# A change to a kernel

A Trainium2 kernel in raw Bass. Each change is traced through the code before it is run; then its result is given, and at the end why.

## The inputs

From the reference program:

~~~python
D_MODEL = 1024
BATCH = 1
SEQ = 1024
DEPTH = 1
DEC_BATCH = 1
DEC_SEQ = 2048
PAST_LEN = 128
D_MIX = D_MODEL
SSD_WIDTH = D_MIX // 2
SSD_HEADDIM = 64
SSD_HEADS = SSD_WIDTH // SSD_HEADDIM
SSD_GROUPS = 2
SSD_STATE = 128
SSD_CONV = 5
SSD_CHUNK = 128
SSD_CONV_CH = SSD_WIDTH + 2 * SSD_GROUPS * SSD_STATE
S5_WIDTH = D_MIX - SSD_WIDTH
S5_GROUP_CH = 16
S5_GROUPS = S5_WIDTH // S5_GROUP_CH
S5_STATE = 64
S5_MIN_DECAY = 1e-4
IN_COLS = SSD_WIDTH + SSD_CONV_CH + 2 * SSD_HEADS + S5_WIDTH
N_EXPERTS = 16
N_EXPERT_GROUPS = 4
EXPERTS_PER_GROUP = N_EXPERTS // N_EXPERT_GROUPS
TOP_K = 2
D_EXPERT = D_MODEL // 2
MOE_BLOCK = 128
DEEPNORM_ALPHA = (2 * DEPTH) ** 0.25
DEEPNORM_BETA = (8 * DEPTH) ** -0.25
LN_EPS = 1e-5
RMS_EPS = 1e-5
kernel_name = 'hymba_ssd_s5_deepnorm_moe_encoder'
~~~

The reference program's inputs, by name, type and shape:

~~~text
x_prompt: float32 [1, 1024, 1024]
x_sample: float32 [1, 2048, 1024]
c_prompt: float32 [1, 1024]
c_sample: float32 [1, 1024]
w_ada: float32 [1, 1024, 6144]
b_ada: float32 [1, 6144]
w_in: float32 [1, 1024, 2064]
conv_w: float32 [1, 5, 1024]
conv_b: float32 [1, 1024]
ssd_a_log: float32 [1, 2, 8]
ssd_dt_bias: float32 [1, 2, 8]
ssd_d: float32 [1, 8]
ssd_norm_w: float32 [1, 512]
s5_lam_re: float32 [1, 2, 32, 64]
s5_lam_im: float32 [1, 2, 32, 64]
s5_log_step: float32 [1, 2, 32]
s5_b_re: float32 [1, 32, 64, 16]
s5_b_im: float32 [1, 32, 64, 16]
s5_c_re: float32 [1, 2, 32, 16, 64]
s5_c_im: float32 [1, 2, 32, 16, 64]
s5_d: float32 [1, 512]
s5_w_glu: float32 [1, 512, 512]
s5_b_glu: float32 [1, 512]
w_out: float32 [1, 1024, 1024]
ln1_g: float32 [1, 1024]
ln1_b: float32 [1, 1024]
ln2_g: float32 [1, 1024]
ln2_b: float32 [1, 1024]
w_router: float32 [1024, 16]
b_router: float32 [16]
w_gate: float32 [1, 16, 1024, 512]
w_up: float32 [1, 16, 1024, 512]
w_down: float32 [1, 16, 512, 1024]
~~~

## The kernel

This version passes the check below. Parts that the changes do not touch are left out, as marked.

~~~python
from contextlib import ExitStack
import numpy as np
import concourse.bass as bass
from concourse import mybir
F32 = mybir.dt.float32
I32 = mybir.dt.int32
ALU = mybir.AluOpType
ACT = mybir.ActivationFunctionType
AX = mybir.AxisListType
P = 128
D = 1024
SAMPLE, PROMPT = 2048, 1024
TOK = SAMPLE + PROMPT
KT = D // P
WIDE = 512
NWIDE = TOK // WIDE
WIDE_SAMPLE = SAMPLE // WIDE
TPW = WIDE // P
NT = TOK // P
# ... lines 20 to 22 left out
SSD = 512
HEADS, HD = 8, 64
STATE = 128
# ... lines 26 to 33 left out
C_S, C_P = SAMPLE // T5, PROMPT // T5
C_ALL = C_S + C_P
HALF = T5 * CH5 // P
SPK = T5 // HALF
NE, NG, EPG, DE = 16, 4, 4, 512
STREAMS, BLK = 2, 64
SQ = 32
QUADS = P // SQ
NBLK = -(-(2 * TOK // BLK + NE - 1) // STREAMS)
# ... lines 43 to 64 left out
    def __init__(self, eng, sem, turn=None, per_turn=0, before=0):
        self.eng, self.sem, self.turn, self.per_turn, self.n, self.before = eng, sem, turn, per_turn, 0, before
# ... lines 67 to 69 left out
    def wait(self, back=0):
# ... lines 71 to 91 left out
def adapt(nc, C, S, c_all, w_ada, b_ada, mod, kinds, load_first, on_vector):
    lo, hi = kinds.start * D, kinds.stop * D
    N = hi - lo
# ... lines 95 to 97 left out
    BUFS = 4
    w = w_ada.rearrange("(p k) n -> p k n", p=P)
    with ExitStack() as ctx:
        sb = lambda n, s: ctx.enter_context(nc.sbuf_tensor(f"ada{lo}_{n}", s, F32))
        ct, cs = sb("ct", [P, 2, KT]), sb("cs", [P, KT, 2])
        wt = sb("wt", [P, BUFS, KS, N])
        rows, bias = sb("rows", [2, N]), sb("bias", [2, N])
        c_in, b_in, act_c, mm, kept, added, out = (S(n) for n in ("c_in", "b_in", "act_c", "mm", "kept", "added", "out"))
# ... lines 106 to 149 left out
def project(nc, C, S, A, zs, u, xb, bc, powers_dram):
    CO = CT
    OUTS = CT + 2 * TPW
    RING = 4
    XB = SSD // P + 2
# ... lines 155 to 161 left out
    with ExitStack() as ctx:
        sb = lambda n, s: ctx.enter_context(nc.sbuf_tensor("pro_" + n, s, F32))
        w = C.w_in
        xt = sb("xt", [P, TPW, D])
        ht = sb("ht", [P, 2, KT, WIDE])
# ... lines 167 to 172 left out
        rows = sb("rows", [P, TPW * XB * P])
# ... lines 174 to 203 left out
        with nc.Block() as block:
# ... lines 205 to 332 left out
            def _(pe):
                def modulations():
# ... lines 335 to 348 left out
                    for k in range(4):
                        tr = pe.transpose(mod_bank[:, k * P:(k + 1) * P], ada_rows[:, k::4], C.ident[:])
                    tr.then_inc(mod_turned, 1)
                def turn(m, k):
                    if k == 0:
                        pe.wait_ge(x_here, m * 16 + 16)
                        if m >= 3:
                            pe.wait_ge(unit_kept, (m - 2) * UNITS)
                    pe.wait_ge(h_ready, m * KT + max(k - 1, 0))
                    for a in range(TPW):
                        tr = pe.transpose(turned[k % 2][:, a * P:(a + 1) * P], xt[:, a, k::KT], C.ident[:])
                    tr.then_inc(transposed, 1)
# ... lines 361 to 374 left out
                def unit(m, e):
                    n = m * UNITS + e
                    pe.wait_ge(activated, m * CT + min(XB, 4 + 2 * e))
                    pe.wait_ge(h_ready, min(m + 3, NWIDE) * KT)
                    pe.wait_ge(unit_kept, max(n - 1, 0))
                    for i in range(4):
                        a, c = divmod(e * 4 + i, XB)
                        tr = pe.transpose(turned[e % 2][:, i * P:(i + 1) * P], out[:, m % 2, c, a * P:(a + 1) * P], C.ident[:])
                    tr.then_inc(unit_mm, 1)
# ... lines 384 to 386 left out
                for m in range(NWIDE):
                    j = m % 2
                    pe.wait_ge(h_ready, (m + 1) * KT)
# ... lines 390 to 415 left out
            def _(act):
                def keep_dt(m):
                    act.wait_ge(dt_mm, m + 1)
                    act.wait_ge(dt_back, m)
                    act.activation(part[:], dt_bank[:, :], ACT.Copy).then_inc(dt_part, 1)
                def evict(m, o):
                    bank = ring[o % RING][:, :]
                    act.wait_ge(product, m * OUTS + o + 1)
                    if o < CO:
# ... lines 425 to 428 left out
                        act.activation(raw[:, o, HALO:HALO + WIDE], bank, ACT.Copy).then_inc(evicted, 1)
                    else:
                        q = m * 2 * TPW + o - CO
                        act.wait_ge(stored[q % RING], q // RING * 16)
                        act.activation(stage[:, q % RING, :], bank, ACT.Silu if o < CO + TPW else ACT.Copy).then_inc(evicted, 1)
                def activate(m, c):
# ... lines 435 to 441 left out
                    act.activation(out[:, m % 2, c, :], acc[:, n % 2, :], ACT.Silu, bias=cb[:, c:c + 1]).then_inc(activated, 1)
                def keep_unit(m, e):
                    act.wait_ge(unit_mm, m * UNITS + e + 1)
                    act.wait_ge(rows_stored, m * 16)
                    act.activation(rows[:, e * WIDE:(e + 1) * WIDE], turned[e % 2][:, :], ACT.Copy).then_inc(unit_kept, 1)
                act.dma_start(ada_bias, A["b_ada"][:, 0:2 * D]).then_inc(bias_here, 16)
# ... lines 448 to 451 left out
                act.wait_ge(ada_mm, KT)
                act.activation(ada_rows, ada_bank[:, :], ACT.Copy).then_inc(ada_kept, 1)
                act.wait_ge(mod_turned, 1)
                for j, to in enumerate((shift, shift, scale, scale)):
                    act.activation(to[:, :, j % 2 * 4:j % 2 * 4 + 4],
                                   mod_bank[:, :].rearrange("p (k c) -> p k c", k=4)[:, :, j * DT32:j * DT32 + 2].rearrange("p k s -> p s k"),
                                   ACT.Identity, bias=float(to is scale)).then_inc(mod_ready, 1)
                act.wait_ge(mod_ready, 4)
                for k in range(KT):
                    act.wait_ge(transposed, k + 1)
                    act.activation(ht[:, 0, k, :], turned[k % 2][:, :], ACT.Identity, scale=scale[:, 0, k:k + 1],
                                   bias=shift[:, 0, k:k + 1]).then_inc(h_ready, 1)
# ... lines 464 to 478 left out
def back_and_states(nc, C, S, dt_bias, a_log, xb, u, turned_dram, hb_dram):
    H2 = 2 * HEADS
    BOTH = 2 * T5 * CH5
    QUARTERS, RING = 4, 4
# ... lines 483 to 485 left out
    with ExitStack() as ctx:
        sb = lambda n, s: ctx.enter_context(nc.sbuf_tensor("bas_" + n, s, F32))
        bias, alog, decay = sb("bias", [P, H2]), sb("alog", [P, H2]), sb("decay", [P, H2])
        v, w_dt, to_end = (sb(n, [P, NT, H2]) for n in ("v", "w_dt", "to_end"))
        rows, xw = sb("rows", [P, 2, SSD + 2 * STATE]), sb("xw", [P, 2, SSD])
# ... lines 491 to 499 left out
        here, soft, expd, summed, decayed = (S(n) for n in ("here", "soft", "expd", "summed", "decayed"))
# ... lines 501 to 517 left out
        with nc.Block() as block:
            @block.sync
            def _(sp):
# ... lines 521 to 527 left out
                def load_rows(i):
# ... lines 529 to 531 left out
                    sp.dma_start(rows[:, i % 2, :], xb[c * P:(c + 1) * P, :]).then_inc(rows_here[i % 2], 16)
# ... lines 533 to 542 left out
                sp.dma_start(bias[:], dt_bias.to_broadcast([P, H2])).then_inc(here, 16)
# ... lines 544 to 558 left out
            def _(pool):
# ... lines 560 to 569 left out
                def chunk(i, j):
# ... lines 571 to 576 left out
                    pool.tensor_tensor(by_head(xw[:, j, :]), by_head(rows[:, j, 0:SSD]), wide(C.dt_to_end[:, c, bwd]), ALU.mult).then_inc(weighted, 1)
# ... lines 578 to 634 left out
            def _(act):
# ... lines 636 to 641 left out
                for n, to in enumerate((C.from_start[:, :, fwd], to_end[:, :, fwd], C.whole[:, :, fwd],
                                        C.from_start[:, :, bwd], to_end[:, :, bwd], C.whole[:, :, bwd])):
                    act.wait_ge(summed, n // 2 * 2 + 2)
# ... lines 645 to 654 left out
                def pair(m, j):
# ... lines 656 to 659 left out
                    for s, (at, n) in enumerate(((0, C_S), (C_S, C_P))):
                        act.activation(ut[:, j, :, :, at:at + n].rearrange("p g k c -> p (g k) c"),
                                       ub[s][:, 0:4 * n].rearrange("p (a c) -> p a c", c=n), ACT.Copy).then_inc(ut_ready, 1)
# ... lines 663 to 665 left out
                    for r in range(2):
                        act.activation(w[:, j, r].rearrange("p k d n -> p (k d n)"), wb[r][:, :], ACT.Copy).then_inc(w_ready, 1)
# ... lines 668 to 670 left out
            def _(pe):
                def turn_u(m, j):
# ... lines 673 to 675 left out
                    for g in range(2):
                        for k in range(HALF):
                            n = g * HALF + k
                            pe.transpose(ub[0][:, n * C_S:(n + 1) * C_S], ps[:, j, n * P:(n + 1) * P], C.ident[0:C_S, 0:C_S])
                            tr = pe.transpose(ub[1][:, n * C_P:(n + 1) * C_P], pp[:, j, n * P:(n + 1) * P], C.ident[0:C_P, 0:C_P])
                    tr.then_inc(turned, 1)
                def turn_weights(m, j):
                    pe.wait_ge(dve_made, (m + 1) * PRE)
                    pe.wait_ge(w_ready, m * 2)
                    for r in range(2):
                        for k in range(HALF):
                            for d in range(2):
                                n = k * 2 + d
                                tr = pe.transpose(wb[r][:, n * P:(n + 1) * P], pre[:, j, r, d, k * P:(k + 1) * P], C.ident[:])
                    tr.then_inc(turned_w, 1)
# ... lines 691 to 720 left out
                for n, (mask, heads) in enumerate(((C.le, fwd), (C.gt, fwd), (C.ones, fwd), (C.ge, bwd), (C.lt, bwd), (C.ones, bwd))):
                    pe.matmul(decay_sums[n], mask[:], C.adt[:, :, heads], start=True, stop=True).then_inc(summed, 1)
# ... lines 723 to 725 left out
def scan_forward(nc, C, S, xb, bc, zs, hb_dram, d_skip, y_ssd):
    with ExitStack() as ctx:
        sb = lambda n, s: ctx.enter_context(nc.sbuf_tensor("fwd_" + n, s, F32))
        h_fore, hb = sb("h_fore", [P, 4, SSD]), sb("hb", [P, 2, SSD])
        rows, chan, z = sb("rows", [P, 2, SSD + 2 * STATE]), sb("chan", [P, 2, 4, P]), sb("z", [P, 2, SSD])
# ... lines 731 to 742 left out
        weighted, mixed, off_read, carried, summed, normed = (
# ... lines 744 to 759 left out
        with nc.Block() as block:
            @block.sync
            def _(sp):
                def load(m, j, later=True):
# ... lines 764 to 766 left out
                    sp.dma_start(rows[:, j, :], xb[piece(m), :]).then_inc(rows_here[j], 16)
                    sp.dma_start(chan[:, j], bc[:, :, piece(m)].rearrange("c p n -> p c n")).then_inc(chan_here[j], 16)
                    after = m + 1 + seq_of(m, NT_SAMPLE)
                    sp.dma_start(hb[:, j, :], flat_h(hb_dram[one(after if isinstance(m, int) else sp.snap(after))])).then_inc(hb_here[j], 16)
                    if later:
                        sp.wait_ge(summed, (m - 1) * 2)
# ... lines 773 to 813 left out
            def _(pe):
# ... lines 815 to 848 left out
                def within(m, j, first=False):
                    pe.wait_ge(skipped, m + 1)
                    if not first:
                        pe.wait_ge(summed, m * 2)
# ... lines 853 to 870 left out
            def _(act):
# ... lines 872 to 877 left out
                def squares(m, j):
                    act.wait_ge(summed, (m + 1) * 2)
                    if later(m):
                        act.wait_ge(rooted, m * 2 - 2)
                    act.activation(square[:], y[:, j, :], ACT.Square, accum_out=total[:, j:j + 1]).then_inc(squared, 1)
# ... lines 883 to 891 left out
                def scale(m, j):
                    act.wait_ge(rooted, (m + 1) * 2)
                    act.nop(nofuse=True)
                    act.activation(y[:, j, :], y[:, j, :], ACT.Copy, scale=root[:, j:j + 1]).then_inc(normed, 1)
# ... lines 896 to 928 left out
            def _(dve):
# ... lines 930 to 959 left out
                def add_self(m, j):
# ... lines 961 to 964 left out
                    dve.tensor_tensor(y[:, j, :], off[:, j, :], self_y[:, :], ALU.add).then_inc(summed, 1)
# ... lines 966 to 968 left out
                def gate(m, j):
                    dve.wait_ge(z_here[j], m // 2 * 16 + 16)
                    dve.wait_ge(summed, m * 2 + 1)
                    dve.tensor_tensor(y[:, j, :], y[:, j, :], z[:, j, :], ALU.mult).then_inc(summed, 1)
# ... lines 973 to 990 left out
def s5_tables(C, S, room, lam_re, lam_im, log_step, b_re, b_im, d_skip):
    PD = PAIRS * 2
    taken = 0
# ... lines 994 to 1071 left out
        for of, out, by_k in ((A["x"], A["sin"], 0.0), (A["p"], A["cos"], 1.0)):
# ... lines 1073 to 1094 left out
        C.powers_made = steps.n
# ... lines 1096 to 1188 left out
def s5_outputs(nc, C, S, turned_dram, kernels, c_re, c_im, yg):
    BUFS = 3
# ... lines 1191 to 1193 left out
    LAGS = 2 * T5 - 1
    STORED_AT = (PAIRS // 2, PAIRS * 3 // 4, PAIRS)
    with ExitStack() as ctx:
        sb = lambda n, s: ctx.enter_context(nc.sbuf_tensor("out5_" + n, s, F32))
# ... lines 1198 to 1211 left out
        with nc.Block() as block:
            @block.sync
            def _(sp):
                sp.dma_start(c[0][:], c_re).then_inc(c_here, 16)
                sp.dma_start(c[1][:], c_im).then_inc(c_here, 16)
                for m in range(PAIRS):
                    j, own = m % BUFS, m // BUFS * 16 + 16
# ... lines 1219 to 1223 left out
                    sp.wait_ge(lags_stored[j], own)
                    for g in range(2):
                        for k in range(HALF):
                            rows = bass.AP(tensor=kernels.tensor, offset=((j * 2 + g) * CH5 * LAGS * CH5) + k * SPK * CH5,
                                           ap=[[CH5, SPK], [LAGS * CH5, CH5], [1, TC]])
                            sp.dma_start(toe[:, j, g, k, :], rows).then_inc(toe_here[j], 16)
# ... lines 1230 to 1335 left out
            def _(act):
                def store(first, last):
                    act.wait_ge(gelued, 4 * last)
                    cols = slice(first * 2 * CH5, last * 2 * CH5)
                    act.dma_start(yg[0:SAMPLE, cols].rearrange("(c t) n -> c t n", t=T5), ys[:, :, cols]).then_inc(out, 16)
                    act.dma_start(yg[SAMPLE:TOK, cols].rearrange("(c t) n -> c t n", t=T5), yp[:, :, cols]).then_inc(out, 16)
                for m in range(PAIRS):
# ... lines 1343 to 1345 left out
                    for s, (y, n) in enumerate(((ys, C_S), (yp, C_P))):
                        for g in range(2):
                            cols = slice((m * 2 + g) * CH5, (m * 2 + g + 1) * CH5)
# ... lines 1349 to 1353 left out
    eng.dma_start(to, row.to_broadcast([P, row.shape[-1]])).then_inc(sem, 16)
def mix_out(nc, C, S, y_ssd, yg, x, mod, W, v_dram, h_dram):
    TURNS = NWIDE // 2
    KY = SSD // P
    WR = 32
    YG = WIDE // SQ
    with ExitStack() as ctx:
        sb = lambda n, s: ctx.enter_context(nc.sbuf_tensor("mix_" + n, s, F32))
        wg, wo, wr = sb("wg", [P, KY, SSD]), sb("wo", [P, KT, D]), sb("wr", [P, KT, WR])
        norm_w, b_glu = sb("norm_w", [P, KY]), sb("b_glu", [P, KY])
        g1, scale, shift = sb("g1", [P, 2, D]), sb("scale", [P, 2, D]), sb("shift", [P, 2, D])
# ... lines 1365 to 1378 stand in the diff
        LN = 8
        NORM_LOADS = 16 * 6
        with nc.Block() as block:
            @block.sync
            def _(sp):
                def load_y(m):
                    wide = bass.ds(m * WIDE, WIDE) if not isinstance(m, int) else slice(m * WIDE, (m + 1) * WIDE)
                    for to, of, here in ((yb, yg, yb_here), (ya, y_ssd, ya_here)):
                        for b in range(QUADS):
                            own = slice(b * SSD // QUADS, (b + 1) * SSD // QUADS)
                            sp.dma_start(to[b * SQ:(b + 1) * SQ], of[wide, own].rearrange("(g q) n -> q g n", q=SQ)).then_inc(here, 16)
# ... lines 1390 to 1395 stand in the diff
                for s in range(2):
                    for kind, to, here in ((4, scale, scale_here), (2, g1, norm_here), (3, shift, norm_here)):
                        sp.dma_start(to[:, s, :], mod[s:s + 1, kind * D:(kind + 1) * D].to_broadcast([P, D])).then_inc(here, 16)
# ... lines 1399 to 1408 stand in the diff
                        sp.wait_ge(y_turned, m * 2)
                        sp.nop(nofuse=True)
                        load_y(m)
# ... lines 1412 to 1417 stand in the diff
                pool.tensor_tensor(pick[:], C.ident[:, 0:NE], C.ident[:, WR:WR + NE], ALU.add).then_inc(picked, 1)
                for q in (2, 3):
                    pool.wait_ge(picked, q - 1)
                    pool.tensor_tensor(pick[:], pick[:], C.ident[:, q * WR:q * WR + NE], ALU.add).then_inc(picked, 1)
                pool.wait_ge(scale_here, 32)
                pool.tensor_scalar(scale[:], scale[:], 1.0, None, ALU.add).then_inc(one_added, 1)
                pool.wait_ge(one_added, 1)
                pool.wait_ge(norm_here, NORM_LOADS)
                with pool.Fori(0, TURNS) as t:
                    for j in range(2):
                        s = pool.snap(seq_of(t, WIDE_SAMPLE // 2))
                        for a in range(TPW):
                            r = a % 2
                            n = (t * 2 + j) * TPW + a
                            pool.wait_ge(ln, n * LN + 5)
                            pool.nop(nofuse=True)
# ... lines 1434 to 1441 stand in the diff
                            pool.nop(nofuse=True)
                            pool.tensor_tensor(h[:, r, :], v[:, r, :], flat(scale[:, bass.ds(s, 1), :]), ALU.mult).then_inc(h_made, 1)
                            pool.wait_ge(h_made, n * 2 + 1)
                            pool.nop(nofuse=True)
                            pool.tensor_tensor(h[:, r, :], h[:, r, :], flat(shift[:, bass.ds(s, 1), :]), ALU.add).then_inc(h_made, 1)
            @block.vector
            def _(dve):
                squares = lambda y: y[:].rearrange("p g (k i) -> p g k i", i=SQ)
                turned_to = lambda y: y.rearrange("p k (g q) -> p g k q", q=SQ)
                def turn_y(m, j):
                    dve.wait_ge(yb_here, (m + 1) * 16 * QUADS)
                    dve.transpose(turned_to(gt[:]), squares(yb)).then_inc(y_turned, 1)
# ... lines 1454 to 1459 stand in the diff
                        m = dve.snap(t * 2 + j) if not isinstance(t, int) else t * 2 + j
# ... lines 1461 to 1467 stand in the diff
                        dve.wait_ge(norm_here, NORM_LOADS)
                        dve.wait_ge(x_here[j], t * 16 + 16)
                        for a in range(TPW):
                            r = a % 2
                            dve.wait_ge(mixed, m * TPW + a + 1)
                            dve.wait_ge(v_stored[r], m * 32 + a // 2 * 16)
                            dve.wait_ge(h_made, m * 2 * TPW + (a - r) * 2)
                            dve.nop(nofuse=True)
                            banks = C.bank[2 + 2 * r:4 + 2 * r]
                            steps.done(dve.tensor_tensor(v[:, r, 0:WIDE], banks[0][:, :], flat(g1[:, bass.ds(s, 1), 0:WIDE]), ALU.mult))
                            dve.tensor_tensor(v[:, r, WIDE:D], banks[1][:, :], flat(g1[:, bass.ds(s, 1), WIDE:D]), ALU.mult).then_inc(mix_read, 1)
                            dve.wait_ge(mix_read, m * TPW + a + 1)
                            steps.then(dve.scalar_tensor_tensor(out=v[:, r, :], in0=xt[:, j, a, :], scalar=ALPHA, in1=v[:, r, :],
                                                                op0=ALU.mult, op1=ALU.add))
                            for q in range(2):
                                steps.done(dve.bn_stats(stats[:, q, :], v[:, r, q * WIDE:(q + 1) * WIDE]))
# ... lines 1484 to 1502 stand in the diff
                        products(m, j, a, 1, range(0, KT // 2))
                        if of:
                            summed(*of)
                        products(m, j, a, 1, range(KT // 2, KT))
                        if a:
                            turn_h(m, a - 1)
                        elif not first:
                            turn_h(m - 1, TPW - 1)
                    if more:
                        turn_gate(m + 1, 1 - j)
                return wide
            @block.tensor
            def _(pe):
                def turn_gate(m, j):
                    pe.wait_ge(wg_here, 16)
                    pe.wait_ge(y_turned, m * 2 + 1)
                    for c in range(KY):
                        pe.wait_ge(taken, m * KY + c - 1 if not isinstance(m, int) or m * KY + c >= 1 else 0)
                        for k in range(KY):
                            mul = pe.matmul(C.bank[c % 2][:, :], wg[:, k, c * P:(c + 1) * P], gt[:, k, :], start=k == 0, stop=k == KY - 1)
                        mul.then_inc(glu_mm, 1)
                def products(m, j, a, q, of=range(KT)):
                    if a == 0 and q == 0:
                        pe.wait_ge(gated, (m + 1) * KY)
                    if q == 0:
                        pe.wait_ge(mix_read, m * TPW + max(a - 1, 0))
                    for k in of:
                        mul = pe.matmul(C.bank[2 + 2 * (a % 2) + q][:, :], yt[:, j, k, a * P:(a + 1) * P], wo[:, k, q * WIDE:(q + 1) * WIDE],
                                        start=k == 0, stop=k == KT - 1)
# ... lines 1532 to 1560 stand in the diff
                    for j in range(2):
# ... lines 1562 to 1579 stand in the diff
                    n, r = m * TPW + a, a % 2
                    rows = bass.ds(n * P, P) if not isinstance(n, int) else slice(n * P, (n + 1) * P)
                    act.wait_ge(ln, (n + 1) * LN)
                    act.nop(nofuse=True)
                    act.wait_ge(v_stored[r], m * 32 + a // 2 * 16)
                    act.nop(nofuse=True)
                    act.activation(kept_v[:, r, :], v[:, r, :], ACT.Copy, scale=ALPHA).then_inc(v_scaled, 1)
                    act.wait_ge(v_scaled, n + 1)
                    act.nop(nofuse=True)
                    act.dma_start(v_dram[rows, :], kept_v[:, r, :]).then_inc(v_stored[r], 16)
# ... lines 1590 to 1599 stand in the diff
                def summed(m, a):
                    n = m * TPW + a
                    act.wait_ge(routed, n + 1)
                    act.nop(nofuse=True)
                    where = bass.ds(n, 1) if not isinstance(n, int) else slice(n, n + 1)
                    act.activation(flat(C.logits[:, where, :]), C.bank[6][:, P:P + NE], ACT.Copy).then_inc(kept, 1)
                act.dma_start(norm_w[:], W["ssd_norm_w"]).then_inc(gate_here, 16)
                act.dma_start(b_glu[:], W["s5_b_glu"]).then_inc(gate_here, 16)
                act.dma_start(wg[:].rearrange("p k n -> p (k n)"), W["s5_w_glu"]).then_inc(wg_here, 16)
                act.wait_ge(gate_here, 32)
                wide = in_order(turn_gate, products, turn_h, logits, summed)
                turn_gate(0, 0)
                act.wait_ge(wo_here, 16)
                for k in range(KY):
                    act.activation(wo[:, k, :], wo[:, k, :], ACT.Copy, scale=norm_w[:, k:k + 1]).then_inc(wo_ready, 1)
                wide(0, 0, first=True)
                wide(1, 1)
                with act.Fori(1, TURNS - 1) as t:
                    for j in range(2):
# ... lines 1619 to 1629 stand in the diff
    S.clear()
def route(nc, C, S, b_router, w_gate, w_up, w_down):
    with ExitStack() as ctx:
        sb = lambda n, s, dt=F32: ctx.enter_context(nc.sbuf_tensor("rou_" + n, s, dt))
        b = sb("b", [P, NE])
        prob, masked, tie, both = (sb(n, [P, NT, NE]) for n in ("prob", "masked", "tie", "both"))
        first, second = sb("first", [P, NT, NE]), sb("second", [P, NT, NE])
        top, top2, one = sb("top", [P, NT]), sb("top2", [P, NT]), sb("one", [P, NT])
        group, group_tie = sb("group", [P, NT, NG]), sb("group_tie", [P, NT, NG])
        down_i, down = sb("down_i", [P, NE], I32), sb("down", [P, NE])
        base, base_b = sb("base", [P, NT + 1, NE]), sb("base_b", [P, NT + 1, NE])
        filled, filled_i = sb("filled", [P, NE]), sb("filled_i", [P, NE], I32)
        ends_a, ends_b = sb("ends_a", [P, NE]), sb("ends_b", [P, NE])
# ... lines 1643 to 1645 left out
        behind, owner, other, real_expert = sb("behind", [P, BLOCKS, NE]), sb("owner", [P, BLOCKS]), sb("other", [P, BLOCKS]), sb("real_expert", [P, BLOCKS])
# ... lines 1647 to 1651 left out
        SLOTS = 2 * NT // 4
        LOG_BLK = BLK.bit_length() - 1
        is_row, of_block = sb("is_row", [P, 4, SLOTS, P]), sb("of_block", [P, 4, SLOTS, 2, NBLK])
        quad_i, quad, piece = sb("quad_i", [P, 1], I32), sb("quad", [P, 1]), sb("piece", [P, QUADS, NBLK])
        fan = sb("fan", [P, QUADS, P])
# ... lines 1657 to 1659 left out
        with nc.Block() as block:
            @block.sync
            def _(sp):
                sp.dma_start(b[:], b_router.to_broadcast([P, NE])).then_inc(b_here, 16)
                sp.wait_ge(steps_done, C.route_ranked)
                first = [sp.value_load(C.expert[0:1, s, 0:1], min_val=0, max_val=NE - 1) for s in range(STREAMS)]
                for to, of, here in ((C.wg, w_gate, C.wg_here), (C.wu, w_up, C.wu_here), (C.wd, w_down, C.wd_here)):
# ... lines 1667 to 1670 left out
            def _(pool):
                pool.iota(down_i[:], pattern=[[-1, NE]], base=NE, channel_multiplier=0).then_inc(made, 1)
# ... lines 1673 to 1677 left out
                for a in range(QUADS):
                    pool.tensor_copy(fan[:, a, :].rearrange("p (b q) -> p b q", b=QUADS),
                                     C.ident[:, a * SQ:(a + 1) * SQ].unsqueeze(1).to_broadcast([P, QUADS, SQ])).then_inc(fanned, 1)
            @block.vector
            def _(dve):
# ... lines 1683 to 1772 left out
                for q in range(4):
                    own = slice(q * SLOTS, (q + 1) * SLOTS)
# ... lines 1775 to 1805 left out
            def _(pe):
                pe.wait_ge(steps_done, C.route_chosen)
                for n, mask in enumerate((C.lt, C.ones)):
                    pe.matmul(C.bank[n][:, 0:NT * NE].rearrange("p (t e) -> p t e", e=NE), mask[:], both[:], start=True, stop=True).then_inc(counted, 1)
# ... lines 1810 to 1815 left out
                pe.wait_ge(fanned, QUADS)
# ... lines 1817 to 1821 left out
def last_norm(nc, S, ctx, half, v_dram, v_summed, ln_g_row, ln_b_row, out_sample, out_prompt):
    BUFS = 6
# ... lines 1824 to 1827 left out
    sb = lambda n, s: ctx.enter_context(nc.sbuf_tensor("las_" + n, s, F32))
# ... lines 1829 to 1832 left out
        S(n) for n in ("last_w_here", "totalled", "centre_found", "squared", "rooted", "centred", "shifted"))
    v_here, stored = ([S(f"last_{n}{j}") for j in range(BUFS)] for n in ("v_here", "stored"))
    def weights(sp):
        sp.dma_start(ln_g[:], ln_g_row.to_broadcast([P, D])).then_inc(w_here, 16)
        sp.dma_start(ln_b[:], ln_b_row.to_broadcast([P, D])).then_inc(w_here, 16)
# ... lines 1838 to 1854 left out
    def statistics(act):
        def sum_up(n):
            act.wait_ge(v_here[n % BUFS], n // BUFS * 16 + 16)
            act.activation(v[:, n % BUFS, :], v[:, n % BUFS, :], ACT.Copy, accum_out=total[:, n:n + 1]).then_inc(totalled, 1)
        def find_centre(n):
            act.wait_ge(totalled, n + 1)
            act.activation(minus[:, n:n + 1], total[:, n:n + 1], ACT.Copy, scale=-1.0 / D).then_inc(centre_found, 1)
        def squares(n):
            act.wait_ge(centre_found, n + 1)
            act.wait_ge(squared, n)
            act.activation(junk[:], v[:, n % BUFS, :], ACT.Square, bias=minus[:, n:n + 1], accum_out=square[:, n:n + 1]).then_inc(squared, 1)
# ... lines 1866 to 1873 left out
    def roots(pool):
        for q in range(len(GROUPS)):
            of = slice(first_of[q], first_of[q + 1])
            pool.wait_ge(squared, first_of[q + 1])
            pool.tensor_scalar(root[:, of], square[:, of], 1.0 / D, EPS, ALU.mult, ALU.add).then_inc(rooted, 1)
            pool.wait_ge(rooted, q * 2 + 1)
            pool.tensor_tensor(root[:, of], root[:, of], half[:].to_broadcast([P, GROUPS[q]]), ALU.pow).then_inc(rooted, 1)
# ... lines 1881 to 1900 left out
def experts(nc, C, S, h_dram, mod, w_gate, w_up, w_down, v_dram, ln_g, ln_b, out_sample, out_prompt):
    TURNS = (NBLK - 4) // 2
    assert NBLK == 2 * TURNS + 4
    KD = DE // P
    with ExitStack() as ctx:
        sb = lambda n, s, dt=F32: ctx.enter_context(nc.sbuf_tensor("exp_" + n, s, dt))
# ... lines 1907 to 1909 left out
        h, ht = sb("h", [P, 2, QUADS, D // QUADS]), sb("ht", [P, 2, KT, P])
# ... lines 1911 to 1932 left out
        with nc.Block() as block:
            @block.sync
            def _(sp):
                for s in range(2):
                    sp.dma_start(g2[:, s, :], mod[s:s + 1, 5 * D:6 * D].to_broadcast([P, D])).then_inc(g2_here, 16)
# ... lines 1938 to 1941 left out
                def load(b, to, of, here, read, expert, other):
                    sp.wait_ge(read, b)
                    sp.nop(nofuse=True)
                    for s in range(STREAMS):
                        sp.dma_start(to[:, s, :], flat_w(of[bass.ds(expert[s], 1)]), cond=other[s]).then_inc(here[s], 16)
# ... lines 1947 to 1960 left out
            def _(pool):
                def gather(b, j, wait=True):
# ... lines 1963 to 1969 left out
                    for a in range(QUADS):
                        pool.indirect_dma_start(out=h[:, j, a, :], out_offset=None, in_=h_dram.rearrange("t (b n) -> (t b) n", b=QUADS),
                                                in_offset=bass.IndirectOffsetOnAxis(ap=index[:, j, a:a + 1], axis=0)).then_inc(h_here[j], 16)
                def add_rows(b, j, first=False):
# ... lines 1974 to 1980 left out
                    for s in range(STREAMS):
                        rows = slice(s * BLK, (s + 1) * BLK)
# ... lines 1983 to 1985 left out
                        pool.indirect_dma_start(out=v_dram, out_offset=bass.IndirectOffsetOnAxis(ap=sink[:, j, s:s + 1], axis=0),
                                                in_=out[rows, j, :], in_offset=None, compute_op=ALU.add).then_inc(added, 16)
# ... lines 1988 to 2005 left out
            def _(pe):
                def hidden(b, j, of, bank, here, done, read):
# ... lines 2008 to 2012 left out
                    for k in range(KT):
                        for s in range(STREAMS):
                            rows = slice(s * BLK, (s + 1) * BLK)
                            mul = pe.matmul(bank[rows, :], ht[:, j, k, rows], of[:, s, k * DE:(k + 1) * DE], start=k == 0, stop=k == KT - 1)
                    mul.then_inc(done, 1)
                def down(b, j):
# ... lines 2019 to 2021 left out
                    for bank, read, q in ((out0, out0_read, 0), (out1, out1_read, 1)):
                        pe.wait_ge(read, b)
                        pe.nop(nofuse=True)
                        for k in range(KD):
                            for s in range(STREAMS):
                                rows = slice(s * BLK, (s + 1) * BLK)
# ... lines 2028 to 2030 left out
                def first():
# ... lines 2032 to 2044 left out
            def _(act):
# ... lines 2046 to 2049 left out
                def result(b, j):
                    act.wait_ge(out1_read, b)
                    act.nop(nofuse=True)
                    act.activation(scale[:], g2[:, 0, :], ACT.Copy, scale=C.row_gate[:, 0, one(b)]).then_inc(half_scale, 1)
                def first():
# ... lines 2055 to 2067 left out
            def _(dve):
                def turn(b, j, reused=True):
                    dve.wait_ge(h_here[j], b // 2 * 16 * QUADS + 16 * QUADS)
                    if reused:
                        dve.wait_ge(up_mm, b - 1)
                        dve.nop(nofuse=True)
                    dve.transpose(ht[:, j].rearrange("p k (a q) -> p a k q", a=QUADS),
                                  h[:, j].rearrange("p a (i k) -> p a k i", k=KT)).then_inc(turned, 1)
# ... lines 2076 to 2091 left out
                def result(b, j):
# ... lines 2093 to 2097 left out
                    dve.tensor_tensor(out[:, j, 0:WIDE], out0[:, :], scale[:, 0:WIDE], ALU.mult).then_inc(out0_read, 1)
                    dve.tensor_tensor(out[:, j, WIDE:D], out1[:, :], scale[:, WIDE:D], ALU.mult).then_inc(out1_read, 1)
                def first():
# ... lines 2101 to 2122 left out
def encoder(nc, A, out_sample, out_prompt):
    def scratch(name, shape, dt=F32):
        return nc.dram_tensor(name, shape, dt, kind="Internal").ap()
    with ExitStack() as ctx:
        C = Kept()
        S = Semaphores(nc, ctx)
        kept = lambda name, shape, dt=F32: ctx.enter_context(nc.sbuf_tensor(name, shape, dt))
        C.ident, C.le, C.ge, C.gt, C.lt, C.ones = (kept(n, [P, P]) for n in ("ident", "le", "ge", "gt", "lt", "ones"))
        C.minus_half = kept("minus_half", [P, 1])
        C.bank = [ctx.enter_context(nc.psum_tensor(f"bank{b}", [P, WIDE], F32)) for b in range(8)]
# ... lines 2133 to 2137 left out
        with ExitStack() as front:
            own = lambda n, s: front.enter_context(nc.sbuf_tensor(n, s, F32))
# ... lines 2140 to 2152 left out
            h_back = scratch("h_back", [NT + 2, P, SSD])
            with ExitStack() as of_dt:
                C.dt, C.adt, C.dt_to_end, C.from_start, C.whole = (
                    of_dt.enter_context(nc.sbuf_tensor(n, [P, NT, 2 * HEADS], F32)) for n in ("dt", "adt", "dt_to_end", "from_start", "whole"))
                back_and_states(nc, C, S, A["ssd_dt_bias"], A["ssd_a_log"], xb, u, turned, h_back)
                scan_forward(nc, C, S, xb, bc, zs, h_back, A["ssd_d"], y_ssd)
            with ExitStack() as of_carry:
                load_powers, on_vector = s5_carry(
                    C, S, lambda n, s: of_carry.enter_context(nc.sbuf_tensor("car_" + n, s, F32)), powers)
                adapt(nc, C, S, A["c"], A["w_ada"][0], A["b_ada"], mod, range(2, 6), load_powers, on_vector)
            s5_outputs(nc, C, S, turned, kernels, A["s5_c_re"], A["s5_c_im"], yg)
        C.logits, C.gate = kept("logits", [P, NT, NE]), kept("gate", [P, NT, 2])
        C.expert, C.other = kept("expert", [P, STREAMS, NBLK], I32), kept("other", [P, STREAMS, NBLK], I32)
        C.source, C.sink = kept("source", [P, QUADS, NBLK], I32), kept("sink", [BLK, STREAMS, NBLK], I32)
        C.row_gate = kept("row_gate", [P, 2, NBLK])
        v, h = scratch("v", [TOK + P, D]), scratch("h", [TOK, D])
        mix_out(nc, C, S, y_ssd, yg, A["x"], mod, A, v, h)
        C.route_ranked = 73
        C.wg, C.wu, C.wd = (kept(n, [P, 2, KT * DE]) for n in ("wg", "wu", "wd"))
        C.wg_here, C.wu_here, C.wd_here = ([ctx.enter_context(nc.semaphore(f"{n}_here{j}")) for j in range(2)] for n in ("wg", "wu", "wd"))
        route(nc, C, S, A["b_router"], A["w_gate"][0], A["w_up"][0], A["w_down"][0])
        experts(nc, C, S, h, mod, A["w_gate"][0], A["w_up"][0], A["w_down"][0], v, A["ln2_g"], A["ln2_b"], out_sample, out_prompt)
def layout(a):
    a = dict(a)
    t = np.ascontiguousarray
    for n in ("x", "c"):
        if n not in a:
            a[n] = np.concatenate([a[n + "_sample"].reshape(-1, D), a[n + "_prompt"].reshape(-1, D)])
            del a[n + "_sample"], a[n + "_prompt"]
    a["conv_w"] = t(a["conv_w"][0].T.reshape(CT, P, TAPS).transpose(1, 0, 2))
    a["conv_b"] = t(a["conv_b"][0].reshape(CT, P).T)
    for n in ("ssd_dt_bias", "ssd_a_log"):
        a[n] = a[n].reshape(1, 2 * HEADS)
    def by_quadrant(x):
        b, k, i = QUADS, SSD // P, SQ
        return x.reshape(b, k, i, -1).transpose(0, 2, 1, 3).reshape(P, k, -1)
    for n in ("ssd_norm_w", "s5_b_glu"):
        a[n] = t(by_quadrant(a[n][0]).reshape(P, -1))
    a["w_out"] = t(np.concatenate([by_quadrant(a["w_out"][0][n * SSD:(n + 1) * SSD]) for n in range(2)], 1).reshape(P, -1))
# ... lines 2192 to 2197 stand in the diff
    for n in ("s5_b_re", "s5_b_im"):
        a[n] = t(a[n][0].reshape(PAIRS, 2, N5, CH5).transpose(1, 2, 0, 3).reshape(P, PAIRS, CH5))
    for n in ("s5_c_re", "s5_c_im"):
        a[n] = t(a[n][0].reshape(2, PAIRS, 2, CH5, N5).transpose(2, 4, 1, 0, 3).reshape(P, PAIRS, 2, CH5))
    return a
OUTPUTS = ((1, PROMPT, D), (1, SAMPLE, D))
def kernel(**inputs):
    import concourse.bacc as bacc
    from concourse.bass_utils import run_bass_kernel_spmd
    nc = bacc.Bacc("TRN2", target_bir_lowering=False, num_devices=1)
    arrays, aps = {}, {}
    for name, a in layout({n: np.asarray(v) for n, v in inputs.items()}).items():
# ... lines 2210 to 2215 left out
~~~

## The check

Each version is built for the chip and then run in the instruction-level simulator with its race detector on. The run must end, and the outputs must be finite and agree with the reference within bounds. A version can fail by a data race, a semaphore race, a deadlock, NaN or inf, wrong values, a read of memory that it has not written, or a refusal by the build. The simulator fills memory that was never written with NaN and refuses most reads of bytes that still belong to an earlier tile.

## Change 1, to the kernel above

~~~diff
--- before.py
+++ after.py
@@ -1365,14 +1365,15 @@
         ln_g, ln_b = sb("ln_g", [P, D]), sb("ln_b", [P, D])
         ya, yb = sb("ya", [P, YG, SSD // QUADS]), sb("yb", [P, YG, SSD // QUADS])
         xt = sb("xt", [P, 2, TPW, D])
-        yt, gt, sg = sb("yt", [P, 2, KT, WIDE]), sb("gt", [P, KY, WIDE]), sb("sg", [P, KY, WIDE])
+        yt, gt = sb("yt", [P, 2, KT, WIDE]), sb("gt", [P, KY, WIDE])
         v, h, ht = sb("v", [P, 2, D]), sb("h", [P, 2, D]), sb("ht", [P, KT, P])
+        hq = sb("hq", [P, P // SQ, D // QUADS])
         kept_v = sb("kept_v", [P, 2, D])
         stats, mean = sb("stats", [P, 2, 6]), sb("mean", [P, 2, 2])
         flat = lambda a: a.rearrange("p a n -> p (a n)")
         gate_here, wg_here, wo_here, wr_here, scale_here, norm_here, ya_here, yb_here, one_added, y_turned, wo_ready, glu_mm, taken, gated, mixed, mix_read, ln, rooted, h_made = (
             S(n) for n in ("gate_here", "wg_here", "wo_here", "wr_here", "scale_here", "norm_here", "ya_here", "yb_here", "one_added", "y_turned", "wo_ready", "glu_mm", "taken", "gated", "mixed", "mix_read", "ln", "rooted", "h_made"))
-        h_turned, h_taken, routed, kept, v_scaled = (S(n) for n in ("h_turned", "h_taken", "routed", "kept", "v_scaled"))
+        h_back, h_turned, routed, kept, v_scaled = (S(n) for n in ("h_back", "h_turned", "routed", "kept", "v_scaled"))
         x_here, v_stored, h_stored = ([S(f"{n}{j}") for j in range(2)] for n in ("x_here", "v_stored", "h_stored"))
         pick, part = sb("pick", [P, NE]), sb("part", [P, P])
         wr_cleared, picked, parted, part_kept = (S(n) for n in ("wr_cleared", "picked", "parted", "part_kept"))
@@ -1390,6 +1391,17 @@
                 def load_x(m, j):
                     wide = bass.ds(m * WIDE, WIDE) if not isinstance(m, int) else slice(m * WIDE, (m + 1) * WIDE)
                     sp.dma_start(xt[:, j], x[wide, :].rearrange("(a p) n -> p a n", p=P)).then_inc(x_here[j], 16)
+                def load_h(m, a):
+                    n = m * TPW + a
+                    rows = bass.ds(n * P, P) if not isinstance(n, int) else slice(n * P, (n + 1) * P)
+                    sp.wait_ge(h_stored[a % 2], m * 32 + a // 2 * 16 + 16)
+                    sp.nop(nofuse=True)
+                    if not isinstance(n, int) or n:
+                        sp.wait_ge(h_turned, n)
+                        sp.nop(nofuse=True)
+                    for b in range(QUADS):
+                        own = slice(b * D // QUADS, (b + 1) * D // QUADS)
+                        sp.dma_start(hq[b * SQ:(b + 1) * SQ], h_dram[rows, own].rearrange("(g q) n -> q g n", q=SQ)).then_inc(h_back, 16)
                 load_y(0)
                 sp.dma_start(wo[:].rearrange("p k n -> p (k n)"), W["w_out"]).then_inc(wo_here, 16)
                 load_x(0, 0)
@@ -1399,10 +1411,12 @@
                 sp.dma_start(ln_g[:], W["ln1_g"].to_broadcast([P, D])).then_inc(norm_here, 16)
                 sp.dma_start(ln_b[:], W["ln1_b"].to_broadcast([P, D])).then_inc(norm_here, 16)
                 sp.wait_ge(wr_cleared, 1)
-                sp.dma_start(wr[:, :, 0:NE], W["w_router"].rearrange("(k p) n -> p k n", p=P)).then_inc(wr_here, 16)
+                sp.dma_start(wr[:, :, 0:NE], W["w_router"]).then_inc(wr_here, 16)
                 sp.wait_ge(y_turned, 2)
                 load_y(1)
                 load_x(1, 1)
+                for a in range(TPW - 1):
+                    load_h(0, a)
                 with sp.Fori(1, TURNS) as t:
                     for j in range(2):
                         m = t * 2 + j
@@ -1412,6 +1426,12 @@
                         sp.wait_ge(ln, (m - 1) * TPW * LN)
                         sp.nop(nofuse=True)
                         load_x(m, j)
+                        load_h(m - 2, TPW - 1)
+                        for a in range(TPW - 1):
+                            load_h(m - 1, a)
+                load_h(NWIDE - 2, TPW - 1)
+                for a in range(TPW):
+                    load_h(NWIDE - 1, a)
             @block.gpsimd
             def _(pool):
                 pool.memset(wr[:], 0.0).then_inc(wr_cleared, 1)
@@ -1434,8 +1454,6 @@
                             pool.tensor_scalar(mean[:, r, 1:2], mean[:, r, 1:2], EPS, None, ALU.add).then_inc(rooted, 1)
                             pool.wait_ge(rooted, n * 2 + 1)
                             pool.tensor_tensor(mean[:, r, 1:2], mean[:, r, 1:2], C.minus_half[:], ALU.pow).then_inc(rooted, 1)
-                            pool.wait_ge(h_turned, (n - r) * 2)
-                            pool.nop(nofuse=True)
                             pool.wait_ge(h_stored[r], (t * 2 + j) * 32 + a // 2 * 16)
                             pool.nop(nofuse=True)
                             pool.wait_ge(ln, (n + 1) * LN)
@@ -1454,6 +1472,13 @@
                     dve.wait_ge(ya_here, (m + 1) * 16 * QUADS)
                     dve.wait_ge(mixed, m * TPW - TPW if not isinstance(m, int) or m else 0)
                     dve.transpose(turned_to(yt[:, j, 0:KY, :]), squares(ya)).then_inc(y_turned, 1)
+                def turn_h(n):
+                    dve.wait_ge(h_back, n * 16 * QUADS + 16 * QUADS)
+                    dve.nop(nofuse=True)
+                    if not isinstance(n, int) or n:
+                        dve.wait_ge(parted, n)
+                        dve.nop(nofuse=True)
+                    dve.transpose(turned_to(ht[:]), squares(hq)).then_inc(h_turned, 1)
                 def turn(t, last):
                     steps = Steps(dve, ln, t, 2 * TPW * LN)
                     for j in range(2):
@@ -1461,7 +1486,7 @@
                         s = dve.snap(seq_of(t, WIDE_SAMPLE // 2)) if not isinstance(t, int) else seq_of(t, WIDE_SAMPLE // 2)
                         for k in range(KY):
                             dve.wait_ge(taken, m * KY + k + 1)
-                            dve.tensor_tensor(yt[:, j, KY + k, :], sg[:, k, :], gt[:, k, :], ALU.mult).then_inc(gated, 1)
+                            dve.tensor_tensor(yt[:, j, KY + k, :], yt[:, j, KY + k, :], gt[:, k, :], ALU.mult).then_inc(gated, 1)
                         if not (last and j):
                             dve.wait_ge(gated, (m + 1) * KY)
                             turn_y(m + 1, 1 - j)
@@ -1484,19 +1509,24 @@
                             steps.wait()
                             dve.nop(nofuse=True)
                             steps.done(dve.bn_aggr(mean[:, r, :], flat(stats[:])))
+                            if not isinstance(m, int) or m * TPW + a >= 2:
+                                turn_h(m * TPW + a - 2)
                             dve.wait_ge(rooted, (m * TPW + a + 1) * 2)
                             steps.then(dve.tensor_scalar(v[:, r, :], v[:, r, :], mean[:, r, 0:1], mean[:, r, 1:2], ALU.subtract, ALU.mult))
                             steps.then(dve.tensor_tensor(v[:, r, :], v[:, r, :], ln_g[:], ALU.mult))
                             steps.done(dve.tensor_tensor(v[:, r, :], v[:, r, :], ln_b[:], ALU.add))
                     steps.end_turn()
                 turn_y(0, 0)
-                with dve.Fori(0, TURNS - 1) as t:
+                turn(0, False)
+                with dve.Fori(1, TURNS - 1) as t:
                     turn(t, False)
                 turn(TURNS - 1, True)
+                turn_h(NT - 2)
+                turn_h(NT - 1)
             def in_order(turn_gate, products, turn_h, logits, summed):
                 def wide(m, j, more=True, first=False):
                     for a in range(TPW):
-                        of = (m, a - 2) if a >= 2 else None if first else (m - 1, a + 2)
+                        of = (m, a - 3) if a >= 3 else None if first else (m - 1, a + 1)
                         products(m, j, a, 0)
                         if of:
                             logits(*of)
@@ -1532,29 +1562,25 @@
                     if q == 1 and KT - 1 in of:
                         mul.then_inc(mixed, 1)
                 def turn_h(m, a):
-                    n = m * TPW + a
-                    pe.wait_ge(h_made, n * 2 + 2)
-                    pe.wait_ge(h_taken, n * 2)
-                    pe.wait_ge(kept, n)
-                    for q in range(2):
-                        for k in range(4):
-                            tr = pe.transpose(C.bank[6 + q][:, k * P:(k + 1) * P], h[:, a % 2, (q * 4 + k) * P:(q * 4 + k + 1) * P], C.ident[:])
-                        tr.then_inc(h_turned, 1)
+                    pass
                 def logits(m, a):
                     n = m * TPW + a
-                    pe.wait_ge(h_taken, n * 2 + 2)
+                    if isinstance(n, int) and n == 0:
+                        pe.wait_ge(wr_here, 16)
+                    pe.wait_ge(h_turned, n + 1)
+                    pe.wait_ge(kept, n)
                     for r in range(2):
                         for q in range(4):
                             mul = pe.matmul(C.bank[6][q * WR:(q + 1) * WR, 0:P], wr[:, q * 2 + r, :], ht[:, q * 2 + r, :], start=r == 0, stop=r == 1)
                     mul.then_inc(parted, 1)
                 def summed(m, a):
                     pe.wait_ge(part_kept, m * TPW + a + 1)
+                    pe.wait_ge(kept, m * TPW + a)
                     pe.matmul(C.bank[6][:, P:P + NE], part[:], pick[:], start=True, stop=True).then_inc(routed, 1)
                 pe.wait_ge(picked, 3)
                 wide = in_order(turn_gate, products, turn_h, logits, summed)
                 turn_gate(0, 0)
                 pe.wait_ge(wo_ready, KY)
-                pe.wait_ge(wr_here, 16)
                 wide(0, 0, first=True)
                 wide(1, 1)
                 with pe.Fori(1, TURNS - 1) as t:
@@ -1562,18 +1588,16 @@
                         wide(t * 2 + j, j)
                 wide(NWIDE - 2, 0)
                 wide(NWIDE - 1, 1, more=False)
-                logits(NWIDE - 1, TPW - 2)
-                summed(NWIDE - 1, TPW - 2)
-                turn_h(NWIDE - 1, TPW - 1)
-                logits(NWIDE - 1, TPW - 1)
-                summed(NWIDE - 1, TPW - 1)
+                for a in range(1, TPW):
+                    logits(NWIDE - 1, a)
+                    summed(NWIDE - 1, a)
             @block.scalar
             def _(act):
                 def turn_gate(m, j):
                     act.wait_ge(gated, m * KY)
                     for c in range(KY):
                         act.wait_ge(glu_mm, m * KY + c + 1)
-                        act.activation(sg[:, c, :], C.bank[c % 2][:, :], ACT.Sigmoid, bias=b_glu[:, c:c + 1]).then_inc(taken, 1)
+                        act.activation(yt[:, j, KY + c, :], C.bank[c % 2][:, :], ACT.Sigmoid, bias=b_glu[:, c:c + 1]).then_inc(taken, 1)
                 def products(m, j, a, q, of=None):
                     pass
                 def turn_h(m, a):
@@ -1590,10 +1614,6 @@
                     act.wait_ge(h_made, n * 2 + 2)
                     act.nop(nofuse=True)
                     act.dma_start(h_dram[rows, :], h[:, r, :]).then_inc(h_stored[r], 16)
-                    act.wait_ge(parted, n)
-                    for q in range(2):
-                        act.wait_ge(h_turned, n * 2 + q + 1)
-                        act.activation(ht[:, q * 4:q * 4 + 4, :].rearrange("p k n -> p (k n)"), C.bank[6 + q][:, :], ACT.Copy).then_inc(h_taken, 1)
                 def logits(m, a):
                     act.wait_ge(parted, m * TPW + a + 1)
                     act.activation(part[:], C.bank[6][:, 0:P], ACT.Copy).then_inc(part_kept, 1)
@@ -1619,11 +1639,12 @@
                         wide(t * 2 + j, j)
                 wide(NWIDE - 2, 0)
                 wide(NWIDE - 1, 1, more=False)
-                logits(NWIDE - 1, TPW - 2)
-                summed(NWIDE - 1, TPW - 2)
+                logits(NWIDE - 1, TPW - 3)
+                summed(NWIDE - 1, TPW - 3)
                 turn_h(NWIDE - 1, TPW - 1)
-                logits(NWIDE - 1, TPW - 1)
-                summed(NWIDE - 1, TPW - 1)
+                for a in range(TPW - 2, TPW):
+                    logits(NWIDE - 1, a)
+                    summed(NWIDE - 1, a)
                 for r in range(2):
                     act.wait_ge(v_stored[r], NT // 2 * 16)
                     act.wait_ge(h_stored[r], NT // 2 * 16)
@@ -2192,6 +2213,7 @@
     by_column = a["s5_w_glu"][0].reshape(SSD, QUADS, SSD // P, SQ).transpose(0, 2, 1, 3).reshape(SSD, SSD)
     a["s5_w_glu"] = t(by_quadrant(by_column).reshape(P, -1))
     a["b_router"] = a["b_router"].reshape(1, NE)
+    a["w_router"] = t(a["w_router"].reshape(QUADS, KT, SQ, NE).transpose(0, 2, 1, 3).reshape(P, KT, NE))
     by_state = lambda x: t(x.reshape(2, PAIRS, 2, N5).transpose(2, 3, 1, 0).reshape(P, 2 * PAIRS))
     a["s5_lam_re"], a["s5_lam_im"] = by_state(a["s5_lam_re"][0]), by_state(a["s5_lam_im"][0])
     a["s5_log_step"] = t(a["s5_log_step"][0].reshape(2, PAIRS, 2).transpose(2, 1, 0).reshape(2, 2 * PAIRS))
~~~

### Trace

1. The diff, in order.
 - Buffers: `sg` goes (8192 bytes per partition) and `hq` [P, 4, 256] comes (4096). Semaphore `h_taken` goes and `h_back` comes.
 - SP: `load_h` reads `h_dram` back into `hq`. The `w_router` load takes a host-arranged array. `load_h` calls come before, in and after the loop.
 - Pool: the `h_turned` wait is removed.
 - DVE: `turn_h` transposes `hq` into `ht`. The gate multiplies in place in `yt`. The t=0 turn is peeled.
 - `in_order`: the lag of logits grows from 2 tiles to 3.
 - PE: `turn_h` becomes `pass`; logits wait on `h_turned`, `kept` and, for n=0, `wr_here`.
 - ACT: the sigmoid goes into `yt`; the copies from banks 6 and 7 into `ht` go; the tail is reordered.
 - Host: `w_router` is permuted.

2. Does the new index order agree with the weights? For quadrant b, `hq[b*32+q, g, n]` holds h[g*32+q, b*256+n]. `squares(hq)` splits n into k (8) and i (32). The 32×32 block transpose puts the value at `ht[b*32+i, k, g*32+q]`. Partition b*32+i at k is therefore feature b*256+k*32+i. The host's `reshape(QUADS, KT, SQ, NE).transpose(0, 2, 1, 3)` puts feature b*256+k*32+i at [b*32+i, k]. They agree. Both views have shape [128, 4, 8, 32], and both sides are fp32 SBUF starting at partition 0. The DMA shapes are [32, 4, 256] on both sides, and for `wr[:, :, 0:NE]` [128, 8, 16] on both.

3. Can `load_h` read rows before they land in DRAM? For n = 4m+a it waits `h_stored[a % 2]` at `m*32 + a//2*16+16`: tile 0 wants 16, tile 2 wants 32, tile 4 (m=1) wants 48. Tiles of one parity are stored in that sequence. The full increment of 16 means that the data has landed, provided no second DMA on that semaphore overlaps. Pool's wait on `h_stored[r]` at `(t * 2 + j) * 32 + a // 2 * 16` before it writes `h[r]` again forces store n-2 to finish before store n can be issued, so increments cannot mix.

4. Can the four loads of tile n+1 fill `h_back` early, or overwrite `hq`? `sp.wait_ge(h_turned, n)` stands before the loads of tile n, and the DVE increments `h_turned` only after waiting `h_back` at n*64+64. One tile is in flight at a time: 64, 128, up to 1536 for n=23. The same wait closes the overwrite of `hq`.

5. `ht` and bank 6. DVE `turn_h(n)` waits `parted >= n`, hence logits of n-1 have finished reading `ht`; PE matmuls complete in order, so the increment on the last one covers all eight. PE logits(n) waits `h_turned` n+1 and `kept` n. `kept` n means ACT has read both regions of bank 6 for all earlier tiles. `summed` waits `part_kept` n+1, so ACT's read of bank 6 is over before PE writes it. ACT writes `part` for n only after `parted` n+1, which follows `kept` n, hence after the n-1 product that read it. Bank 7 is no longer used here.

6. Removed waits. Pool's `h_turned` wait guarded PE's reads of `h`; PE no longer reads `h`, and the only remaining reader on another engine is the ACT store, covered by `h_stored`. ACT's `parted` wait guarded `ht`, now guarded on DVE. PE's `h_made` and `h_taken` waits go with the transposes.

7. Sigmoid into `yt[:, j, KY + c, :]`. Could PE still be reading that half for m-2? ACT waits `glu_mm` at m*KY+c+1. PE issues those matmuls after all products of m-1, so products of m-2 are complete, matmuls completing in program order. The DVE's own writes for m-2 lie below `gated` m*KY. The DVE multiply waits `taken` m*KY+k+1, and products wait `gated` (m+1)*KY. `turn_y` writes only `0:KY`. The call `turn_gate(m + 1, 1 - j)` supplies the right j.

8. Deadlock, at slot n on each engine. PE: products q0 of n, logits n-3, products q1 of n. ACT: logits and summed n-3, then store n-1. DVE: statistics of n, `turn_h(n-2)`, normalisation of n. PE logits n-3 need DVE slot n-1, which needs `mixed` n (PE slot n-1), the store of n-3 (ACT slot n-2) and `parted` n-3 (PE logits n-4, slot n-1, before its q1 half). Every dependency points to an earlier slot. ACT's store of n-1 waits `ln` n*8, DVE slot n-1, likewise earlier.

9. SP's single queue, first trips: `load_y(1)` and `load_x(1, 1)` precede load_h 0, 1, 2. Tile 2 waits `h_turned` 2, made at DVE slot 3. Then m=2: `y_turned` 4 comes from DVE at m=0, `ln` 32 from slot 3; `load_y(2)` is needed at slot 4 and `load_h(0, 3)` at slot 5. For general m, `load_y(m)` follows load_h of tile 4m-6, which needs DVE slot 4m-5 and ACT's store in its slot 4m-5; it is needed at DVE slot 4m-4. `load_x(m)` needs slot 4m-5, and the next load_h, tile 4m-5, is needed at slot 4m-3. No cycle. At m=5 the loop loads tiles 15 to 18; the tail loads 19, then 20 to 23. All 24 appear once.

10. Lag ends. First wide: a=3 gives (0, 0), so the Python test `n == 0` emits the `wr_here` wait. Wide 1 gives tiles 1, 2, 3, 4; the last gives 17 to 20. PE's tail does 21, 22, 23. ACT does 21, store 23, then 22 and 23. DVE's tail turns 22 and 23 after turning 21 in slot 23. `turn_h(23)` needs ACT's store 23, which needs only tile 21's logits, and `parted` 23, which needs `kept` 22 from summed(21). It drains.

11. The peeled DVE turn passes int t=0, as the last turn passes int; m*TPW+a-2 is skipped for tiles 0 and 1, and the loop with t=1 and the last turn cover the rest. `turn_h` increments `h_turned`, not `ln`, so LN stays 8. The body of `Steps` is left out; an int turn is already used there. Space falls by 4096 bytes.

12. Weighing: no fault survives. The riskiest new access is the read of `h_dram` into `hq`, closed by `sp.wait_ge(h_stored[a % 2], m * 32 + a // 2 * 16 + 16)` with the `h_turned` wait. The second risk is the three-tile lag, which resolves in every slot traced. The forecast is a pass; what remains is the unseen lines.

Verdict before the run: it passes the check (chance of passing: 84 in 100).

### Result

The version passed the check. It also gave the right result on a Trainium2 chip.

## Why change 1 passed

A near version failed with a data race:

~~~text
PsumBankConflict: PSUM bank conflict (core 0): PE WRITE(bank6) and the earlier Activation READ(bank6) both use PSUM bank 6, partitions 0-31, and nothing orders them: the earlier instruction is Activation instruction #1148 and engine PE is only synchronized with Activation instructions through #1147.
Prior Instruction I-10636 : ACT Activation out=[dt.float32@logits_set+16:[[384, 128], [1, 16]]] in=[dt.float32@bank6_set+128:[[512, 128], [1, 16]], 0, 1, 0] func=ActivationFunctionType.Copy  update:S[count22_w_in_here1]++1
[cut]
~~~

From that version to this one:

~~~diff
--- before.py
+++ after.py
@@ -1569,5 +1569,5 @@
                         pe.wait_ge(wr_here, 16)
                     pe.wait_ge(h_turned, n + 1)
-                    pe.wait_ge(part_kept, n)
+                    pe.wait_ge(kept, n)
                     for r in range(2):
                         for q in range(4):
~~~

The place where the near version broke is PSUM bank 6, used by PE's `logits` and `summed` matmuls and by both ACT reads of a tile. For tile n, `logits` writes columns `0:P`; `summed` then writes `P:P + NE`, which ACT copies into `C.logits`, incrementing `kept`. The removed PE `turn_h` carried `pe.wait_ge(kept, n)`. Here `pe.wait_ge(kept, n)` stands in PE `logits`, so ACT has finished its copy of tile n-1 before PE writes the bank again.

The near version waited there on `part_kept` n. That adds nothing: `summed` of n-1 had already waited for it, and it covers only the read of `0:P`. The later `pe.wait_ge(kept, m * TPW + a)` in `summed` comes after the `logits` writes. The message's prior read, `bank6_set+128` into `logits_set+16`, is ACT's `summed` copy; the PE write on partitions 0-31 is likely the first quadrant of the next `logits`.

The columns differ, but the message treats the bank and partitions as the conflict. The Trainium skill's PSUM page gives the same rule: two engines must not touch one bank × quadrant at once, disjoint columns included. The near version on a chip: not run.

The trace in hindsight. The forecast was right. Step 5 decided it: `kept` n means that ACT has read both regions of bank 6 for all earlier tiles, and `part_kept` n+1 orders `summed` after ACT's other read. Step 6 lists the waits removed with the transposes without the `pe.wait_ge(kept, n)` that went too, but step 5 quotes its replacement. Step 12 ranks the DRAM reload as riskiest; the near run shows bank 6 to be a place where one line matters. In step 8, "Every dependency points to an earlier slot" is too wide: within slot n, ACT's `logits` waits for PE's `parted` and PE's `summed` for ACT's `part_kept`, but these follow one another and close no cycle. Step 11 rests on the left-out body of `Steps`. The pass settles for the simulator the doubts over `hq` and the three-tile lag, and the chip run gave the right result.

To carry over. When a change removes a block that held a wait and moves its bank's next writer, check that the new writer waits for the other engine's last read of that PSUM bank and quadrant, even in other columns, and not for an earlier read of it.
